# A change to a kernel

A Trainium2 kernel in raw Bass. Each change is traced through the code before it is run; then its result is given, and at the end why.

## The inputs

From the reference program:

~~~python
D_MODEL = 1024
BATCH = 1
SEQ = 512
DEPTH = 2
N_A_LAYERS = DEPTH // 2
N_B_LAYERS = DEPTH - N_A_LAYERS
EXPAND = 2
D_A = EXPAND * D_MODEL
POOL_WINDOWS = (2, 4, 8, 16)
N_POOL_GROUPS = len(POOL_WINDOWS)
POOL_GW = D_A // N_POOL_GROUPS
ATTN_PAIRS = ((128, 1), (512, 4), (2048, 16))
N_GROUPS = len(ATTN_PAIRS)
N_HEADS = 16
HEAD_DIM = D_MODEL // N_HEADS
D_B = N_HEADS * HEAD_DIM
BLK = 128
DN_ALPHA = (2 * DEPTH) ** 0.25
DN_BETA = (8 * DEPTH) ** -0.25
LN_EPS = 1e-5
NEG_INF = -1e30
DEPTH_2 = 1
MIX_W = 1024
CONV_K = 3
CONV_GROUPS = 8
HEAD_DIM_2 = 64
N_KV = 4
HPG = N_HEADS // N_KV
KV_W = N_KV * HEAD_DIM_2
L_CMP = 32
STRIDE_CMP = 16
CMP_HIDDEN = 128
L_SEL = 64
N_SEL_BLOCKS = 16
WINDOW = 512
Q_BLOCK = 16
CHUNK = 128
GM_GROUPS = 8
GM_GW = MIX_W // GM_GROUPS
N_BRANCH = 3
EPS = 1e-6
NEG = -1e30
A_OFF = 0
A_COLS = 4 * MIX_W
B_OFF = A_OFF + A_COLS
B_COLS = 2 * MIX_W + 6 * KV_W + 3 * N_HEADS
C_OFF = B_OFF + B_COLS
C_COLS = 3 * MIX_W
G_OFF = C_OFF + C_COLS
def setup_inputs(seed=0):
    out = dict(first_inputs(seed))
    for name, value in second_inputs(seed + 1).items():
        if name != "x":
            out[name + "_2"] = value
    for name, value in third_inputs(seed + 2).items():
        if name != "x":
            out[name + "_3"] = value
    return out
def setup_inputs(seed=0):
    import zlib
    import numpy as np
    out = dict(_drawn_inputs(seed))
    spreads = {}
    factors = {'norm2_w_3': 3.184}
    for name, (base, spread) in spreads.items():
        noise = np.random.default_rng([zlib.crc32(name.encode()), seed]).standard_normal(out[name].shape)
        drawn = base * np.exp(spread * noise) if base else spread * noise
        out[name] = __import__('jax').numpy.asarray(drawn.astype(out[name].dtype))
    for name, factor in factors.items():
        out[name] = (out[name] * factor).astype(out[name].dtype)
    return out
~~~

## The kernel

This version passes the check below. Parts that the changes do not touch are left out, as marked.

~~~python
import math
import numpy as np
import concourse.bass as bass
from concourse import mybir
from contextlib import ExitStack
F32 = mybir.dt.float32
F32R = mybir.dt.float32r
ACT = mybir.ActivationFunctionType
ALU = mybir.AluOpType
AX = mybir.AxisListType
P = 128
S = 512
D = 1024
KT = D // P
# ... lines 15 to 61 left out
def hybrid_jobs():
# ... lines 63 to 71 left out
    early = early_gates()
    post = [(n, m) for n in ("g1", "br0", "br1", "gv", "u", "gz", "g2", "br2", "o")
            for m in range(KT) if (n, m) not in early]
# ... lines 75 to 95 left out
def build(nc, d, out_t):
# ... lines 97 to 99 left out
    with ctx:
# ... lines 101 to 114 left out
        def sem(name):
            phase_sems.append(nc.alloc_semaphore(name=name))
            return phase_sems[-1]
# ... lines 118 to 133 left out
        psum = ctx.enter_context(nc.psum_tensor("psum", [P, 8, S], F32))
# ... lines 135 to 199 left out
        def keep_low(pool, t, j, hi, hi_in, lo_in):
            pool.wait_ge(hi_in, j + 1)
            nc.gpsimd.tensor_tensor(lo_part(t), ring[:, t % RING * 1024:(t % RING + 1) * 1024],
                                    hi[j % len(hi)].bitcast(F32), ALU.subtract)
            pool.drain().then_inc(lo_in, 1)
        def keep_store(sp, t, j, hi, lo_in, kept, to):
            sp.wait_ge(lo_in, j + 1)
            sp.dma_start(half_store[to, 0], hi[j % len(hi)].bitcast(F32)).then_inc(kept, 16)
            sp.dma_start(half_store[to, 1], lo_part(t).bitcast(F32)).then_inc(kept, 16)
        def halve_tiles(pool, t0, n):
            for t in range(t0, t0 + n):
                i = split_no[t]
                src = ring[:, t % RING * 1024:(t % RING + 1) * 1024]
                pool.wait_ge(w_in[t % RING], 16 * (t // RING + 1))
                if i - NHI in split_tiles:
                    pool.wait_ge(w_used, split_tiles[i - NHI] + 1)
                if t == 0:
                    nc.gpsimd.tensor_scalar(hi_part(t)[:, 0:256], src[:, 0:256], 1.0, 1.0, ALU.mult, ALU.mult)
                    pool.drain()
                    nc.gpsimd.tensor_tensor(lo_part(t)[:, 0:256], src[:, 0:256], hi_part(t)[:, 0:256].bitcast(F32),
                                            ALU.subtract)
                    pool.drain().then_inc(first_part, 1)
                    nc.gpsimd.tensor_scalar(hi_part(t)[:, 256:], src[:, 256:], 1.0, 1.0, ALU.mult, ALU.mult)
                    pool.drain()
                    nc.gpsimd.tensor_tensor(lo_part(t)[:, 256:], src[:, 256:], hi_part(t)[:, 256:].bitcast(F32),
                                            ALU.subtract)
                    pool.drain().then_inc(w_split, 1)
                    continue
                nc.gpsimd.tensor_scalar(hi_part(t), src, 1.0, 1.0, ALU.mult, ALU.mult)
                pool.drain()
                nc.gpsimd.tensor_tensor(lo_part(t), src, hi_part(t).bitcast(F32), ALU.subtract)
                pool.drain().then_inc(w_split, 1)
        def parts_of(t, width=P):
            return (w.rearrange("p (b m) -> p b m", m=width) for w in (hi_part(t), lo_part(t)))
        def three(out, w_hi, w_lo, a_hi, a_lo, start, stop):
            nc.tensor.matmul(out, w_hi, a_hi, start=start, stop=False)
            nc.tensor.matmul(out, w_hi, a_lo, start=False, stop=False)
            return nc.tensor.matmul(out, w_lo, a_hi, start=False, stop=stop)
        def tile_columns(pe, t, bank, hi, lo, k0=0, n_k=KT, lo_sem=None, kept=None, midway=None,
                         ks=range(KT)):
            pe.wait_ge(w_split, split_no[t] + 1)
            w_hi, w_lo = parts_of(t)
            if k0 + ks[0] == 0:
                bank_take(pe, bank)
            for k in ks:
                if lo_sem is not None:
                    pe.wait_ge(lo_sem, k0 + k + 1)
                if kept is not None and k == KT - 1:
                    pe.wait_ge(*kept)
                last = three(psum[:, bank], w_hi[:, k], w_lo[:, k], hi[k0 + k], lo[k0 + k],
                             k0 + k == 0, k0 + k == n_k - 1)
                if midway is not None and k == ks[0] + 1:
                    midway()
            if ks[-1] == KT - 1:
                last.then_inc(w_used, 1 if kept is None else 2)
        def tiles_together(pe, jobs, hi, lo, lo_sem):
            parts = []
            for t, bank in jobs:
                pe.wait_ge(w_split, split_no[t] + 1)
                bank_take(pe, bank)
                parts.append((bank, *parts_of(t)))
            for k in range(KT):
                pe.wait_ge(lo_sem, k + 1)
                for i, (bank, w_hi, w_lo) in enumerate(parts):
                    last = three(psum[:, bank], w_hi[:, k], w_lo[:, k], hi[k], lo[k], k == 0, k == KT - 1)
                    if k == KT - 1:
                        last.then_inc(w_used, 1)
        def singles(t0, n):
            return [as_r(t0 + i, 1) for i in range(n)]
        mod2 = small[:, 16:40]
        a_col, g_col = small[:, 40:48], small[:, 48:56]
        mod3 = small[:, 88:184].rearrange("p (m i) -> p m i", i=2)
        row_used, row_last = [0] * ROW_SLOTS, [0] * ROW_SLOTS
        b_ada = par[:, PCOL["b_ada"]:PCOL["b_ada"] + 24]
        def residual_norm(block, w0, per_out, a_hi, a_lo, a_sem, resid, z, h, h_hi, h_lo, sq0, scale_of,
                          bias_of, name, begun=0, square_next=None, before_finish=None):
            SUMMED = KT - 1 if square_next is None else KT - 2
            st = tiles(sq0 + 2, 2)
            sq = [tiles(t, 1)[:, 0] for t in (50, 51, 52, 53, sq0, sq0 + 1)]
            sq_sum, shift_sq = (tiles(t, 1)[:, 0] for t in (54, 55))
            HELD = 4
            n_w = 1 + KT - begun if begun else KT * per_out
            rest_done, held_in, late_in = sem(name + "rest_done"), sem(name + "held"), sem(name + "late")
            sq_added, sq_total = sem(name + "sq_added"), sem(name + "sq_total")
            centre_in, shift_in, shift_sq_in = sem(name + "centre"), sem(name + "shift"), sem(name + "shift_sq")
# ... lines 285 to 290 stand in the diff
            def out_bank(m):
                return 6 if begun and m == begun else m % 4
            def tiles_used(m):
                return w0 + (1 + max(0, m + 1 - begun) if begun else (m + 1) * per_out)
            @block.sync
            def _(sp):
                load_tiles(sp, w0 + RING, n_w)
            @block.gpsimd
            def _(pool):
                halve_tiles(pool, w0, n_w)
                for k in range(1, SUMMED):
                    pool.wait_ge(squared, k + 1)
# ... lines 303 to 312 stand in the diff
                    bank_take(pe, 4)
                    pe.wait_ge(held_in, 1)
                    nc.tensor.matmul(psum[:, 4], mean_d, st[:, 1], start=True, stop=True).then_inc(centre_in, 1)
                AHEAD = 3
                for m in range(KT):
                    midway = held_mean if m == KT - 2 else None
                    if m < begun:
                        if m == 0:
                            pe.wait_ge(a_sem, AHEAD)
                            tile_columns(pe, w0 + 1, out_bank(begun), a_hi, a_lo, ks=range(AHEAD))
                            pe.wait_ge(w_split, split_no[w0] + 1)
                            pe.wait_ge(a_sem, KT)
                        w_hi, w_lo = parts_of(w0)
                        bank_take(pe, m % 4)
                        three(psum[:, m % 4], w_hi[:, m], w_lo[:, m], a_hi[KT - 1], a_lo[KT - 1], True,
                              True).then_inc(rest_done if m < begun - 1 else w_used, 1)
                    elif begun:
                        tile_columns(pe, w0 + 1 + m - begun, out_bank(m), a_hi, a_lo, midway=midway,
                                     ks=range(AHEAD if m == begun else 0, KT))
                    else:
                        for part in range(per_out):
                            tile_columns(pe, w0 + m * per_out + part, m % 4, a_hi, a_lo, part * KT,
                                         per_out * KT, a_sem if m == 0 else None,
                                         midway=midway if part == 0 else None)
                bank_take(pe, 7)
                pe.wait_ge(late_in, 1)
                nc.tensor.matmul(psum[:, 7], mean_d, st[:, 1], start=True, stop=False)
                pe.wait_ge(centred, KT)
                nc.tensor.matmul(psum[:, 7], mean_d, z[:, KT - 1], start=False, stop=True).then_inc(shift_in, 1)
                bank_take(pe, 5)
                for k in range(SUMMED, KT - 1):
                    pe.wait_ge(squared, k + 1)
                    nc.tensor.matmul(psum[:, 5], mean_d, sq[k % 6], start=(k == SUMMED), stop=False)
                pe.wait_ge(sq_total, 1)
                nc.tensor.matmul(psum[:, 5], mean_d, sq_sum, start=(SUMMED == KT - 1), stop=False)
                pe.wait_ge(squared, KT)
                nc.tensor.matmul(psum[:, 5], mean_d, sq[(KT - 1) % 6], start=False, stop=True).then_inc(power_in, 1)
                stay_busy(pe, 6, 5 if square_next is None else 4)
            @block.vector
            def _(dve):
                def finish(m):
                    if before_finish is not None:
                        before_finish(dve, m)
                    if begun and m < begun - 1:
                        dve.wait_ge(rest_done, m + 1)
                    else:
                        dve.wait_ge(w_used, tiles_used(m))
                    if m < begun:
                        nc.vector.tensor_tensor(z[:, m], z[:, m], psum[:, m % 4], ALU.add).then_inc(bk_free[m % 4], 1)
                    else:
                        nc.vector.scalar_tensor_tensor(z[:, m], resid[:, m], ALPHA, psum[:, out_bank(m)],
                                                       ALU.mult, ALU.add).then_inc(bk_free[out_bank(m)], 1)
                def centre(k):
                    nc.vector.scalar_tensor_tensor(z[:, k], psum[:, 4], -KT / HELD, z[:, k], ALU.mult,
                                                   ALU.add).then_inc(centred, 1)
                def unshift(k):
                    nc.vector.tensor_tensor(z[:, k], z[:, k], psum[:, 7], ALU.subtract)
                def scale(k):
                    nc.vector.scalar_tensor_tensor(z[:, k], z[:, k], scale_of(k), psum[:, 5], ALU.mult,
                                                   ALU.mult).then_inc(scaled_k, 1)
                def low(k):
                    if h_lo is None:
                        return
                    dve.wait_ge(h_hi_in, k + 1)
                    nc.vector.scalar_tensor_tensor(h_lo[k], z[:, k], bias_of(k), h_hi[k].bitcast(F32),
                                                   ALU.add, ALU.subtract).then_inc(h_lo_in, 1)
                finish(0)
                for m in range(1, HELD):
                    finish(m)
                    dve.drain()
                    nc.vector.tensor_tensor(st[:, 1], st[:, 1] if m > 1 else z[:, 0], z[:, m], ALU.add)
                dve.drain().then_inc(held_in, 1)
                for m in range(HELD, KT - 2):
                    finish(m)
                dve.drain()
                dve.wait_ge(centre_in, 1)
                for k in range(KT - 2):
                    centre(k)
                finish(KT - 2)
                dve.drain()
                centre(KT - 2)
                nc.vector.tensor_tensor(st[:, 1], z[:, HELD], z[:, HELD + 1], ALU.add)
                nc.vector.scalar_tensor_tensor(z[:, KT - 1], psum[:, 4], -KT / (HELD * ALPHA), resid[:, KT - 1],
                                               ALU.mult, ALU.add).then_inc(bk_free[4], 1)
                dve.drain()
                nc.vector.tensor_tensor(st[:, 1], st[:, 1], z[:, KT - 2], ALU.add).then_inc(late_in, 1)
                dve.wait_ge(w_used, tiles_used(KT - 1))
                nc.vector.scalar_tensor_tensor(z[:, KT - 1], z[:, KT - 1], ALPHA, psum[:, (KT - 1) % 4],
# ... lines 401 to 413 stand in the diff
                dve.wait_ge(rooted_s, 1)
# ... lines 415 to 424 stand in the diff
                low(KT - 1)
                dve.sem_inc(bk_free[5], 1)
            @block.scalar
            def _(act):
                def shifted(k):
                    nc.scalar.activation(h[:, k], z[:, k], ACT.Identity, bias=bias_of(k)).then_inc(h_late_in, 1)
                nc.scalar.preload_act_table_set(LN_EXP)
                for k in range(KT):
                    act.wait_ge(centred, k + 1)
                    if k >= 6:
# ... lines 435 to 441 stand in the diff
                nc.scalar.activation(psum[:, 5], st[:, 0], ACT.Exp, scale=-0.5).then_inc(rooted_s, 1)
                if square_next is None:
                    for k in range(KT):
                        act.wait_ge(scaled_k, k + 1)
                        nc.scalar.activation(h_hi[k], z[:, k], ACT.Identity, bias=bias_of(k)).then_inc(h_hi_in, 1)
                        nc.scalar.activation(h[:, k], z[:, k], ACT.Identity, bias=bias_of(k))
                else:
                    for k in range(KT):
                        act.wait_ge(scaled_k, k + 1)
                        square_next(act, k, z[:, k], bias_of(k))
                    last_shifts.append((h_in, h_late_in, shifted))
            return h_lo_in if square_next is None else last_shifts[0]
        row_in_s, row_read = [], []
        def row_fetch(eng, j, s, at):
            if row_used[s]:
                eng.wait_ge(row_read[0], row_last[s])
            eng.dma_start(arena[:, at * S:at * S + 1024], d["mod_rows"][j]).then_inc(row_in_s[s], 16)
            row_used[s] += 1
            row_last[s] = j + 1
        def row_dot(dve, j, s, use, at, junk, i, vec):
            dve.wait_ge(row_in_s[s], 16 * use)
            return nc.vector.scalar_tensor_tensor(arena[:, junk * S:junk * S + 1024],
                                                  arena[:, at * S:at * S + 1024], 1.0, vec, ALU.mult, ALU.mult,
                                                  accum_out=mod3[:, j, i:i + 1] if j < ROWS_MOD else
                                                  mod2[:, j - ROWS_MOD:j - ROWS_MOD + 1])
        def first_block(block):
            x_in = tiles(0, KT)
            x_hi, x_lo = singles(8, 8), singles(16, 8)
            pl = tiles(40, 16)
            p_hi, p_lo = singles(24, 16), singles(40, 16)
            sg = tiles(60, 16)
            g_hi, g_lo = singles(8, 16), singles(60, 16)
            PADS = 16
            WID = PADS + S
            ubuf = [arena[:, 56 * S + b * WID:56 * S + (b + 1) * WID] for b in range(2)]
            sbuf = [arena[:, 56 * S + 2 * WID:56 * S + 3 * WID], arena[:, 76 * S:76 * S + WID]]
            NEAR = 2 * P
            dist0 = arena[:, 76 * S:76 * S + NEAR + 3]
            dist12 = arena[:, 76 * S + S + 4:76 * S + S + 260]
            ubuf_ones = arena[:, 40 * S:41 * S]
            x_got = [sem(f"x_got{k}") for k in range(KT)]
            con_got, par_got = sem("con_got"), sem("par_got")
            x_hi_in, x_lo_in = sem("x_hi_in"), sem("x_lo_in")
            u_in, u_free, pads = sem("u_in"), sem("u_free"), sem("pads")
            p_raw, p_hi_in, p_lo_in = sem("p_raw"), sem("p_hi_in"), sem("p_lo_in")
            grp_half, g_raw, g_hi_in, g_lo_in = sem("grp_half"), sem("g_raw"), sem("g_hi_in"), sem("g_lo_in")
            dist_in = sem("dist_in")
            C0, W0, V0, Q0 = 32, 40, 56, 80
            O0 = Q0 + 56 + KEPT_FIRST
            keeps = first_keeps()
            keep_hi = [as_r(74, 2)]
            keep_hi_in, keep_lo_in, kept_in = sem("f_keep_hi"), sem("f_keep_lo"), sem("f_kept")
            def keeps_to(f):
                return sum(k <= f for k in keeps)
            def q_at(p, i):
                return Q0 + 7 * p + i + (keeps_to(7 * (p - 1) + i) if p else 0)
            def keep_at(j):
                p, i = divmod(keeps[j], 7)
                return q_at(p + 1, i) - 1
            row_in_s.extend(sem(f"row_in{s}") for s in range(ROW_SLOTS))
            row_read.append(sem("row_read"))
            cb_in, cb_ready, cr_in, cr_ready = sem("cb_in"), sem("cb_ready"), sem("cr_in"), sem("cr_ready")
            cb = arena[:, 56 * S:60 * S]
            c3_row, c2_row = arena[:, 60 * S:62 * S], arena[:, 62 * S:64 * S]
            row_at_1, junk_1 = (40, 42, 44, 46, 32, 34, 36), 38
            row_at_2 = (64, 66, 68, 70, 72)
            LATE_SLOTS = len(row_at_2)
            to_split(0, Q0)
            for p in range(KT):
                for i in range(7):
                    to_split(q_at(p, i), 1)
            to_split(O0, 9 + 2)
            @block.sync
            def _(sp):
                load_tiles(sp, 0, 1)
                for k in range(KT):
                    sp.dma_start(x_in[:, k], d["x_t"][k * P:(k + 1) * P]).then_inc(x_got[k], 16)
                load_tiles(sp, 1, RING - 1)
                sp.dma_start(con[:], d["con"]).then_inc(con_got, 16)
                sp.dma_start(par[:], d["par"]).then_inc(par_got, 16)
                load_tiles(sp, RING, C0)
            @block.gpsimd
            def _(pool):
                halve_tiles(pool, 0, C0)
# ... lines 526 to 564 left out
            def _(dve):
# ... lines 566 to 570 left out
                for k in range(KT):
                    dve.wait_ge(x_hi_in, k + 1)
                    nc.vector.tensor_tensor(x_lo[k], x_in[:, k], x_hi[k].bitcast(F32),
                                            ALU.subtract).then_inc(x_lo_in, 1)
                def low(o):
                    dve.wait_ge(p_hi_in, o + 1)
                    nc.vector.tensor_tensor(p_lo[o], pl[:, o], p_hi[o].bitcast(F32),
                                            ALU.subtract).then_inc(p_lo_in, 1)
                dve.wait_ge(con_got, 16)
                for o in range(16):
# ... lines 581 to 592 left out
                    nc.vector.scalar_tensor_tensor(pl[:, o], src[:, PADS:], 1.0 / WINDOWS[g],
                                                   u[:, PADS:], ALU.mult,
                                                   ALU.subtract).then_inc(u_free, 1)
# ... lines 596 to 607 left out
            def _(pool):
                halve_tiles(pool, C0, 8)
# ... lines 610 to 644 left out
            def _(dve):
                def low(o):
                    dve.wait_ge(g_hi_in, o + 1)
                    nc.vector.tensor_tensor(g_lo[o], sg[:, o], g_hi[o].bitcast(F32),
                                            ALU.subtract).then_inc(g_lo_in, 1)
# ... lines 650 to 703 left out
            def _(pool):
                halve_tiles(pool, V0, 24)
# ... lines 706 to 828 left out
            def _(pool):
                for p in range(PAIRS):
                    for i in range(7):
# ... lines 832 to 834 left out
                        halve_tiles(pool, q_at(p, i), 1)
                halve_tiles(pool, O0, EARLY)
            @block.tensor
            def _(pe):
# ... lines 839 to 878 left out
                for n in range(NU):
# ... lines 880 to 889 left out
                    if filler(n) is not None:
# ... lines 891 to 920 left out
            def _(dve):
# ... lines 922 to 950 left out
                def low(p):
                    dve.wait_ge(o_hi_in, p + 1)
                    nc.vector.tensor_tensor(o_lo[p], gated[:, p], o_hi[p].bitcast(F32),
                                            ALU.subtract).then_inc(o_lo_in, 1)
# ... lines 955 to 979 left out
            def _(act):
# ... lines 981 to 992 left out
                for n in range(NU):
# ... lines 994 to 1009 left out
                    if filler(n) is not None:
# ... lines 1011 to 1023 left out
            def pre_square(act, k, src, bias):
                if k >= 4:
                    act.wait_ge(pre_summed, k - 3)
                nc.scalar.activation(pre_sq[:, k % 4], src, ACT.Square, bias=bias).then_inc(pre_squared, 1)
# ... lines 1028 to 1032 left out
        def hybrid_block(block, squared, summed_k, x_in, x_late_in, shifted):
# ... lines 1034 to 1059 left out
            sq, st = tiles(64, 4), tiles(68, 2)
# ... lines 1061 to 1094 left out
            def _(sp):
# ... lines 1096 to 1099 left out
                sp.wait_ge(squared, KT)
# ... lines 1101 to 1109 left out
            def _(pool):
                for job in (pre + slots)[2:] + post[0:NHI]:
                    halve_tiles(pool, at[job], 1)
            @block.tensor
            def _(pe):
                bank_take(pe, 4)
                for k in range(KT):
                    pe.wait_ge(squared, k + 1)
# ... lines 1118 to 1168 left out
            def _(act):
                act.wait_ge(summed_k, KT)
                nc.scalar.activation(st[:, 0], psum[:, 4], ACT.Ln, bias=ccol("eps"))
                act.drain()
                nc.scalar.activation(psum[:, 4], st[:, 0], ACT.Exp, scale=-0.5).then_inc(rooted_s, 1)
# ... lines 1174 to 1229 left out
            def _(dve):
                dve.wait_ge(rooted_s, 1)
                def low(k):
                    dve.wait_ge(h_hi_in, k + 1)
                    nc.vector.scalar_tensor_tensor(h_lo[k], h[:, k], mod2[:, k:k + 1], h_hi[k].bitcast(F32),
                                                   ALU.add, ALU.subtract).then_inc(h_lo_in, 1)
# ... lines 1236 to 1244 left out
                nc.vector.tensor_tensor(wgl_lo, wgl, wgl_hi.bitcast(F32), ALU.subtract).then_inc(wgl_lo_in, 1)
# ... lines 1246 to 1638 left out
            def _(pool):
                for job in with_kept[NHI:]:
# ... lines 1641 to 1648 left out
                    halve_tiles(pool, at[job], 1)
                halve_tiles(pool, CT0, N_CT)
# ... lines 1651 to 1659 left out
            def _(act):
# ... lines 1661 to 1672 left out
                def take(job):
# ... lines 1674 to 1679 left out
                    if kind in ("br0", "br1", "br2"):
# ... lines 1681 to 1685 left out
                        if kind == "br2":
# ... lines 1687 to 1692 left out
                            if m == KT - 1:
# ... lines 1694 to 1696 left out
                                for k in range(KT):
                                    nc.scalar.activation(sqc[:, k], ctx_h[:, k], ACT.Square).then_inc(c_sq, 1)
# ... lines 1699 to 1747 left out
                    else:
# ... lines 1749 to 1751 left out
                        nc.scalar.activation(sqo[:, m % 2], psum[:, b], ACT.Square).then_inc(bk_free[b], 1)
# ... lines 1753 to 1782 left out
                for k in range(KT):
# ... lines 1784 to 1792 left out
                    nc.scalar.activation(square, x[:, k], ACT.Square).then_inc(x_sq, 1)
# ... lines 1794 to 1809 left out
            def _(dve):
                def cut_low(lo, src, hi, hi_sem, lo_sem):
                    for k in range(KT):
                        dve.wait_ge(hi_sem, k + 1)
                        nc.vector.tensor_tensor(lo[k], src[:, k], hi[k].bitcast(F32),
                                                ALU.subtract).then_inc(lo_sem, 1)
# ... lines 1816 to 1843 left out
                for j in range(4):
                    nc.vector.scalar_tensor_tensor(vt[:, j], vt[:, j], stats[:, 48 + 2 * j:49 + 2 * j],
                                                   ln_bc[:, 0:D], ALU.subtract, ALU.mult)
# ... lines 1847 to 1853 left out
                def low_g(m):
                    dve.wait_ge(yg_hi_in, m + 1)
                    nc.vector.tensor_tensor(yg_lo[m], yg[:, m], yg_hi[m].bitcast(F32),
                                            ALU.subtract).then_inc(yg_lo_in, 1)
# ... lines 1858 to 1873 left out
                def low_m(m):
                    dve.wait_ge(mg_hi_in, m + 1)
                    nc.vector.tensor_tensor(mg_lo[m], mg[:, m], mg_hi[m].bitcast(F32),
                                            ALU.subtract).then_inc(mg_lo_in, 1)
# ... lines 1878 to 1903 left out
                def low_ctx(k):
                    dve.wait_ge(c_hi_in, k + 1)
                    nc.vector.tensor_tensor(ctx_lo[k], ctx_h[:, k], ctx_hi[k].bitcast(F32),
                                            ALU.subtract).then_inc(c_lo_in, 1)
# ... lines 1908 to 1935 left out
                def low_n(k):
                    dve.wait_ge(n_hi_in, k + 1)
                    nc.vector.tensor_tensor(n_lo[k], hn[:, k], n_hi[k].bitcast(F32), ALU.subtract).then_inc(n_lo_in, 1)
# ... lines 1939 to 1952 left out
        def recurrent_heads(block, hn, n_lo_in, kept_in):
# ... lines 1954 to 1977 left out
            def _(pool):
                halve_tiles(pool, T0, H0 - T0)
# ... lines 1980 to 2137 left out
            st = [arena[:, 71 * S + 768 + t * 384:71 * S + 768 + (t + 1) * 384].rearrange("p (c n) -> p c n", n=P)
# ... lines 2139 to 2167 left out
            def outputs(pe, hd):
# ... lines 2169 to 2172 left out
                for c in range(4):
                    fwd = st[0][:, c - 1] if c else seed[0][:, hd]
                    bwd = st[1][:, c] if c < 3 else seed[1][:, hd]
# ... lines 2176 to 2188 left out
            def squares(act, hd):
# ... lines 2190 to 2192 left out
                nc.scalar.activation(o_r, psum[:, 6], ACT.Square).then_inc(sq_done, 1)
# ... lines 2194 to 2452 left out
            def _(dve):
# ... lines 2454 to 2461 left out
                def sums(hd):
# ... lines 2463 to 2474 left out
                    for t, op in ((0, ALU.subtract), (1, ALU.add)):
# ... lines 2476 to 2482 left out
                def diff(s):
# ... lines 2484 to 2495 left out
                    nc.vector.tensor_tensor(k_lo, ref_f, f_key, ALU.subtract)
                    nc.vector.tensor_tensor(q_hi, f[:, :, 1], ref_f, ALU.subtract)
                    nc.vector.tensor_tensor(q_lo, ref_b, b[:, :, 0], ALU.subtract)
                    nc.vector.tensor_tensor(k_hi, b_key, ref_b, ALU.subtract).then_inc(diff_done, 1)
# ... lines 2500 to 2524 left out
                def states(hd, t):
# ... lines 2526 to 2528 left out
                    for c in range(3):
# ... lines 2530 to 2532 left out
                        else:
                            src = st[t][:, at + 1 if t else at - 1]
                        end = e_end[:, 4 + at + 1:4 + at + 2] if t else e_end[:, at:at + 1]
                        last = nc.vector.scalar_tensor_tensor(st[t][:, at], src, end, psum[:, 4 + t, chunk(at)],
# ... lines 2537 to 2590 left out
        def recurrent_tail(block, mod, a2, head_done, out_done, b_in, y_hi_in, sig_b0, outputs, mean_square, squares,
# ... lines 2592 to 2638 left out
            mean_done, squared = sem("t_mean_done"), sem("t_squared")
# ... lines 2640 to 2664 left out
            def _(pool):
# ... lines 2666 to 2680 left out
                def add_square(k):
                    pool.wait_ge(squared, k + 1)
# ... lines 2683 to 2685 left out
                for i in range(KEPT_TAIL, len(order)):
                    halve_tiles(pool, at[order[i]], 1)
# ... lines 2688 to 2696 left out
                halve_tiles(pool, B0, END - B0)
            @block.tensor
            def _(pe):
# ... lines 2700 to 2731 left out
                pe.wait_ge(squared, KT)
# ... lines 2733 to 2737 left out
            def _(act):
# ... lines 2739 to 2759 left out
                def square(k):
# ... lines 2761 to 2763 left out
                    nc.scalar.activation(sq[:, k % 2], cv[:, k], ACT.Square).then_inc(squared, 1)
# ... lines 2765 to 2790 left out
                nc.scalar.activation(sq[:, 0], psum[:, 6], ACT.Square).then_inc(squared, 1)
# ... lines 2792 to 2811 left out
            def _(dve):
                def low(k):
                    dve.wait_ge(y_hi_in, k + 1)
                    nc.vector.tensor_tensor(y_lo[k], yg[:, k], y_hi[k].bitcast(F32),
                                            ALU.subtract).then_inc(y_lo_in, 1)
# ... lines 2817 to 2876 left out
                def unshift(k):
                    nc.vector.tensor_tensor(cv[:, k], cv[:, k], psum[:, 6], ALU.subtract)
                def low_c(k):
                    dve.wait_ge(c_hi_in, k + 1)
                    nc.vector.tensor_tensor(c_lo[k], psum[:, (2, 5)[k % 2]], y_hi[k].bitcast(F32),
                                            ALU.subtract).then_inc(c_lo_in, 1)
                dve.wait_ge(squared, KT + 1)
                unshift(0)
                dve.wait_ge(power_in, 1)
                nc.vector.tensor_tensor(psum[:, 7], psum[:, 7], sq[:, 0], ALU.subtract).then_inc(var_in, 1)
# ... lines 2887 to 2925 left out
            def _(dve):
                def low(m):
                    dve.wait_ge(mg_hi_in, m + 1)
                    nc.vector.tensor_tensor(m_lo[m], mg[:, m], m_hi[m].bitcast(F32),
                                            ALU.subtract).then_inc(mg_lo_in, 1)
# ... lines 2931 to 2954 left out
                def low2(k):
                    dve.wait_ge(h_hi_in, k + 1)
                    nc.vector.scalar_tensor_tensor(h_lo[k], h2[:, k], mod[:, 24 + k, 0:1], h_hi[k].bitcast(F32),
                                                   ALU.add, ALU.subtract).then_inc(h_lo_in, 1)
# ... lines 2959 to 2967 left out
            def _(act):
# ... lines 2969 to 2975 left out
                for m in range(KT):
# ... lines 2977 to 2979 left out
                    nc.scalar.activation(sq2[:, m % 2] if m else st2[:, 1], x[:, m], ACT.Square).then_inc(sq_done, 1)
# ... lines 2981 to 3036 left out
            def _(dve):
# ... lines 3038 to 3059 left out
                def low(f):
                    dve.wait_ge(gt_hi_in, f + 1)
                    nc.vector.tensor_tensor(t_lo[f], gt[:, f], t_hi[f].bitcast(F32),
                                            ALU.subtract).then_inc(gt_lo_in, 1)
# ... lines 3064 to 3113 left out
            def _(act):
# ... lines 3115 to 3117 left out
                for m in range(KT):
# ... lines 3119 to 3121 left out
                    nc.scalar.activation(sq3[:, m % 2] if m else st3[:, 1], x[:, m], ACT.Square).then_inc(o_sq, 1)
# ... lines 3123 to 3313 left out
~~~

## The check

Each version is built for the chip and then run in the instruction-level simulator with its race detector on. The run must end, and the outputs must be finite and agree with the reference within bounds. A version can fail by a data race, a semaphore race, a deadlock, NaN or inf, wrong values, a read of memory that it has not written, or a refusal by the build. The simulator fills memory that was never written with NaN and refuses most reads of bytes that still belong to an earlier tile.

## Change 1, to the kernel above

~~~diff
--- before.py
+++ after.py
@@ -285,6 +285,8 @@
             power_in, var_in = sem(name + "power"), sem(name + "var")
             centred, squared = sem(name + "centred"), sem(name + "squared")
             rooted_s, scaled_k = sem(name + "rooted"), sem(name + "scaled")
+            shift_kept, late_shifted = sem(name + "shift_kept"), sem(name + "late_shifted")
+            LATE = KT if square_next is None else KT - 3
             h_hi_in, h_lo_in = sem(name + "h_hi"), sem(name + "h_lo")
             h_in, h_late_in = sem(name + "h"), sem(name + "h_late")
             last_shifts = []
@@ -303,10 +305,15 @@
                     nc.gpsimd.tensor_tensor(sq_sum, sq[0] if k == 1 else sq_sum, sq[k % 6], ALU.add)
                     pool.drain().then_inc(sq_added if k < SUMMED - 1 else sq_total, 1)
                 if square_next is not None:
-                    halve_tiles(pool, w0 + n_w, 2)
+                    pool.wait_ge(squared, KT)
+                    pool.wait_ge(shift_kept, 1)
+                    for k in range(LATE, KT):
+                        nc.gpsimd.tensor_tensor(z[:, k], z[:, k], st[:, 1], ALU.subtract).then_inc(late_shifted, 1)
+                    halve_tiles(pool, w0 + n_w, 1)
                     for k in range(5):
                         pool.wait_ge(scaled_k, k + 1)
                         nc.gpsimd.tensor_scalar(h[:, k], z[:, k], bias_of(k), None, ALU.add).then_inc(h_in, 1)
+                    halve_tiles(pool, w0 + n_w + 1, 1)
             @block.tensor
             def _(pe):
                 def held_mean():
@@ -401,13 +408,19 @@
                                                ALU.mult, ALU.add).then_inc(centred, 1)
                 dve.drain().then_inc(bk_free[(KT - 1) % 4], 1)
                 dve.wait_ge(squared, KT)
-                dve.wait_ge(shift_sq_in, 1)
+                if square_next is None:
+                    dve.wait_ge(shift_sq_in, 1)
+                else:
+                    dve.wait_ge(shift_kept, 1)
                 early = 1 if square_next is None else 2
+                middle = 2 if square_next is None else 3
                 for k in range(early):
                     unshift(k)
                 dve.wait_ge(power_in, 1)
+                if square_next is not None:
+                    dve.wait_ge(shift_sq_in, 1)
                 nc.vector.tensor_tensor(psum[:, 5], psum[:, 5], shift_sq, ALU.subtract).then_inc(var_in, 1)
-                ahead = early + 2
+                ahead = early + middle
                 for k in range(early, ahead):
                     unshift(k)
                 dve.drain()
@@ -415,10 +428,12 @@
                 for k in range(KT):
                     if k == ahead:
                         dve.drain()
-                    if k == KT - ahead:
+                    if k == LATE - ahead:
                         dve.drain().then_inc(bk_free[7], 1)
+                    if k >= LATE:
+                        dve.wait_ge(late_shifted, k - LATE + 1)
                     scale(k)
-                    if k + ahead < KT:
+                    if k + ahead < LATE:
                         unshift(k + ahead)
                     if k >= 1:
                         low(k - 1)
@@ -435,7 +450,12 @@
                         act.wait_ge(sq_added, k - 5)
                     nc.scalar.activation(sq[k % 6], z[:, k], ACT.Square).then_inc(squared, 1)
                 act.wait_ge(shift_in, 1)
-                nc.scalar.activation(shift_sq, psum[:, 7], ACT.Square).then_inc(shift_sq_in, 1)
+                if square_next is None:
+                    nc.scalar.activation(shift_sq, psum[:, 7], ACT.Square).then_inc(shift_sq_in, 1)
+                else:
+                    nc.scalar.activation(st[:, 1], psum[:, 7], ACT.Copy)
+                    act.drain().then_inc(shift_kept, 1)
+                    nc.scalar.activation(shift_sq, st[:, 1], ACT.Square).then_inc(shift_sq_in, 1)
                 act.wait_ge(var_in, 1)
                 nc.scalar.activation(st[:, 0], psum[:, 5], ACT.Ln, bias=ccol("eps_ln"))
                 act.drain()
~~~

### Trace

1. The hunks, in order.
   - Hunk 1: new semaphores `shift_kept` and `late_shifted`. `LATE` is 8 when `square_next` is None, else 5.
   - Hunk 2 (Pool): waits on `squared` and `shift_kept`, three subtractions on z[5..7] using `st[:, 1]`, and the two `halve_tiles` are split around the `h` writes.
   - Hunk 3 (DVE): the wait before `unshift` changes to `shift_kept`, the `shift_sq_in` wait moves down, and `middle` sets `ahead`.
   - Hunk 4 (DVE): the scale loop uses `LATE` and waits on `late_shifted`.
   - Hunk 5 (ACT): bank 7 is copied to `st[:, 1]`, a drain increments `shift_kept`, then Square reads the copy.

2. The call with `square_next` None: `early` 1, `middle` 2, `ahead` 3, `LATE` 8. The drain with `bk_free[7]` falls at k = 5, as `KT - ahead` did. `k >= LATE` never holds, and `k + ahead < 8` is the old test. ACT and DVE take the old branches and Pool skips its block. The two new semaphores are allocated and idle. This path is unchanged.

3. The other call: `early` 2, `middle` 3, `ahead` 5, `LATE` 5. DVE unshifts z[0], z[1], then z[2], z[3], z[4]. In the loop `LATE - ahead` is 0, so k = 0 drains and increments `bk_free[7]` once. `k + 5 < 5` never holds, so DVE unshifts nothing more. Pool subtracts from 5, 6, 7. Each of the eight columns is shifted exactly once, and bank 7 is released exactly once.

4. Is `st[:, 1]` still needed when ACT overwrites it? DVE's last write carries `late_in`. PE reads it in `nc.tensor.matmul(psum[:, 7], mean_d, st[:, 1], start=True, stop=False)`, then issues the matmul on z[7] with `shift_in`. The Trainium skill's TensorE page states that matmuls start and complete in program order, so `shift_in` covers both reads. ACT copies only after `act.wait_ge(shift_in, 1)`. The earlier `held_mean` read also precedes `centre_in`. The overwrite is ordered.

5. Does Pool read the copy before it has landed? `act.drain().then_inc(shift_kept, 1)` follows the Copy, and Pool waits `shift_kept` at 1. The PSUM page says a standalone completion signal should sit on a drain, which waits for the engine to go idle. The same drain covers ACT's own Square of `st[:, 1]`, so that same-engine read is not stale.

6. Are z[5..7] free when Pool writes in place? Apart from DVE's own in-place updates, their readers are DVE's sum z[4] + z[5], the sum with z[6], the ACT squares, and PE's matmul on z[7]. ACT square k follows `centred` k+1, and `squared` 8 covers all eight squares. DVE's sum of z[4] and z[5], and the sum with z[6], precede the drain or instruction that leads to `late_in`, which PE waits for before `shift_in`. PE's z[7] read ends before `shift_in`, hence before `shift_kept`. DVE's last write of z[7] increments `centred` to 8. Pool waits for both chains. No unordered reader is found in the printed lines.

7. Does DVE scale before the Pool writes complete? For k = 5 it waits for 1, k = 6 for 2, k = 7 for 3. Each increment sits on its `tensor_tensor`, and the GPSIMD page says completion requires all eight cores with data landed. Each core takes the instructions in sequence, so count 1 means z[5]. Only Pool increments this semaphore, and only three times. The waits have one meaning each.

8. Bank 7: can ACT and DVE collide? DVE's first `unshift` waits `shift_kept`, which follows the drained Copy. ACT's later Square reads SBUF instead of PSUM, and Pool reads the SBUF copy. PE cannot retake the bank before DVE's k = 0 drain, which follows unshift 4. The dropped early `shift_sq_in` wait leaves no second reader on the bank.

9. Bank 5: DVE waits `power_in`, then `shift_sq_in`, then subtracts `shift_sq`. The value is written before it is read, and PE has finished. ACT waits `var_in` before Ln, as before. Nothing new overlaps there.

10. Could the new Pool waits close a cycle? Before them Pool finishes `halve_tiles(pool, w0, n_w)` and the square sums up to `sq_total`. `shift_kept` needs ACT, then PE's `shift_in`, then DVE's `late_in` and `centred`; those need splits already made. PE's bank 5 sums need only `sq_total` and `squared`. The two later tiles, w0+n_w and w0+n_w+1, belong to the next phase, which takes `(pre + slots)[2:]`. They are still halved in the same order, so `w_split` counts keep their meaning. Pool's `scaled_k` waits for 1 to 5 need DVE scales 0 to 4, which need no Pool result of this hunk; scales 5 to 7 need subtractions already issued. No cycle appears.

11. Does a later write hit the longer-lived `st[:, 1]`? The candidate is `pre_square`, which ACT runs after `scaled_k`; scales 0 to 4 do not wait for Pool. If `pre_sq` shared the tile at `sq0 + 3`, `pre_square` could overwrite it while Pool reads. The printed hybrid lines show `sq, st = tiles(64, 4), tiles(68, 2)`, but the definition of `pre_sq` and the value of `sq0` are left out. Nothing printed shows an overlap. This stays the least closed point.

12. Legality: Pool's operands z and st are SBUF tiles, so the no-PSUM rule holds. ACT Copy reads PSUM and writes SBUF; the ScalarE page lists copy in every table set, so the loaded set serves. The shift values are the same and copied in fp32 as far as the tile views show, so the arithmetic is unchanged. Two semaphores more per call is small growth.

13. Weighing: every printed chain closes. The riskiest new access is Pool's in-place subtraction on z[5..7], closed by `pool.wait_ge(squared, KT)` with `pool.wait_ge(shift_kept, 1)` before it and `dve.wait_ge(late_shifted, k - LATE + 1)` after it. The left-out location of `pre_sq` leaves some doubt, a data race if it overlaps. The forecast is a pass.

Verdict before the run: it passes the check (chance of passing: 76 in 100).

### Result

The version passed the check. It also gave the right result on a Trainium2 chip.

## Why change 1 passed

A near version failed with a data race:

~~~text
PsumBankConflict: PSUM bank conflict (core 0): DVE READ(psum) and the earlier Activation READ(psum) both use PSUM bank 7, partitions 0-31, and nothing orders them: the earlier instruction is Activation instruction #567 and engine DVE is only synchronized with Activation instructions through #566.
Prior Instruction I-9640 : ACT Activation out=[dt.float32@arena_set+30208:[[43008, 128], [1, 512]]] in=[dt.float32@psum_set+3584:[[4096, 128], [1, 512]], 0, 1, 0] func=ActivationFunctionType.Copy  update:S[l2_shift_kept]++1
[cut]
~~~

From that version to this one:

~~~diff
--- before.py
+++ after.py
@@ -409,5 +409,8 @@
                 dve.drain().then_inc(bk_free[(KT - 1) % 4], 1)
                 dve.wait_ge(squared, KT)
-                dve.wait_ge(shift_sq_in, 1)
+                if square_next is None:
+                    dve.wait_ge(shift_sq_in, 1)
+                else:
+                    dve.wait_ge(shift_kept, 1)
                 early = 1 if square_next is None else 2
                 middle = 2 if square_next is None else 3
@@ -415,4 +418,6 @@
                     unshift(k)
                 dve.wait_ge(power_in, 1)
+                if square_next is not None:
+                    dve.wait_ge(shift_sq_in, 1)
                 nc.vector.tensor_tensor(psum[:, 5], psum[:, 5], shift_sq, ALU.subtract).then_inc(var_in, 1)
                 ahead = early + middle
@@ -425,6 +430,4 @@
                         dve.drain()
                     if k == LATE - ahead:
-                        if LATE < KT:
-                            dve.wait_ge(shift_kept, 1)
                         dve.drain().then_inc(bk_free[7], 1)
                     if k >= LATE:
@@ -448,7 +451,10 @@
                     nc.scalar.activation(sq[k % 6], z[:, k], ACT.Square).then_inc(squared, 1)
                 act.wait_ge(shift_in, 1)
-                nc.scalar.activation(shift_sq, psum[:, 7], ACT.Square).then_inc(shift_sq_in, 1)
-                if square_next is not None:
-                    nc.scalar.activation(st[:, 1], psum[:, 7], ACT.Copy).then_inc(shift_kept, 1)
+                if square_next is None:
+                    nc.scalar.activation(shift_sq, psum[:, 7], ACT.Square).then_inc(shift_sq_in, 1)
+                else:
+                    nc.scalar.activation(st[:, 1], psum[:, 7], ACT.Copy)
+                    act.drain().then_inc(shift_kept, 1)
+                    nc.scalar.activation(shift_sq, st[:, 1], ACT.Square).then_inc(shift_sq_in, 1)
                 act.wait_ge(var_in, 1)
                 nc.scalar.activation(st[:, 0], psum[:, 5], ACT.Ln, bias=ccol("eps_ln"))
~~~

The place most likely to break is PSUM bank 7. ACT must read it for the copy, and DVE reads it in `unshift`: `nc.vector.tensor_tensor(z[:, k], z[:, k], psum[:, 7], ALU.subtract)`. The rule, from the Trainium skill's PSUM page, is that two engines may not touch one bank and quadrant at once, reads against reads included; the message states the checker's form of it.

The near version kept `dve.wait_ge(shift_sq_in, 1)` before the first `unshift`. Its ACT stream ran Square from bank 7 first, raising `shift_sq_in`, then Copy from bank 7. That wait therefore covered only the Square, likely #566. The Copy, #567, matches the message: input at psum_set+3584, which is 7 × 512, and update on `l2_shift_kept`. The DVE reader is not named; likely it is the first `unshift`. The near version's own `shift_kept` wait stood later, before the bank 7 release.

Here the Copy comes first, `act.drain().then_inc(shift_kept, 1)` follows it, and DVE waits on `shift_kept` before any `unshift`. ACT's Square then reads `st[:, 1]` in SBUF, so ACT has no bank 7 read left. The drain also orders that Square and Pool's subtractions after the copy has landed.

The trace in hindsight. The forecast was right, and step 8 decided it: the first `unshift` waits for the drained Copy, and the later Square has left bank 7. Step 5 closed the same-engine read of the copy.

Step 10 is false in "PE's bank 5 sums need only `sq_total` and `squared`": they also stand behind `bank_take(pe, 5)` and PE's earlier bank 7 matmuls. No cycle follows, and the finished run confirms that.

Step 11 rested on left-out lines for `pre_sq` and `sq0`. The message's output offset 30208 is 59 × 512, which likely puts `st[:, 1]` in tile 59. The pass settles that the checker found no overlap there. Step 10's reading of the two later tiles also leaned on partly hidden lists.

To carry over. When a change adds a second read of a PSUM bank on one engine, check that the semaphore another engine waits on before its own access to that bank is raised after the last of those reads, not the first.
